# A change to a kernel

A Trainium2 kernel in Tile for eight cores. Each change is traced through the code before it is run; then its result is given, and at the end why.

## The inputs

From the reference program:

~~~python
D_MODEL = 1024
BATCH = 1
SEQ = 2048
DEPTH = 1
CONV_CH = D_MODEL // 4
CONV_GROUPS = 4
CONV_WIDTH = 31
RET_VDIM = 64
RET_KDIM = RET_VDIM // 2
RET_HEADS = (3 * D_MODEL // 8) // RET_VDIM
RET_CHUNK = 128
ATT_HDIM = 64
ATT_HEADS = (3 * D_MODEL // 8) // ATT_HDIM
DILATED_BRANCHES = ((128, 1), (512, 4), (2048, 16))
ATT_BLOCK = 128
N_BUCKETS = 32
MAX_DISTANCE = 2048
D_FF = 4 * D_MODEL
EPS = 1e-6
ROPE_BASE = 10000.0
NEG_INF = -1e30
RET_W = RET_HEADS * RET_VDIM
ATT_W = ATT_HEADS * ATT_HDIM
MIX_W = CONV_CH + RET_W + ATT_W
IN_SIZES = (2 * CONV_CH, RET_HEADS * RET_KDIM, RET_HEADS * RET_KDIM, RET_W, RET_W, ATT_W, ATT_W, ATT_W)
IN_W = sum(IN_SIZES)
IN_SPLITS = [sum(IN_SIZES[:i + 1]) for i in range(len(IN_SIZES) - 1)]
kernel_name = "hybrid_conv_retention_dilated_attn"
F32 = jnp.float32
_drawn_inputs = setup_float32
def setup_float32(seed: int = 0) -> dict:
    key = jax.random.key(0)
    ks = jax.random.split(key, 15)
    nrm = lambda k, shape: jax.random.normal(k, shape, F32)
    return {
        "x": nrm(ks[0], (BATCH, SEQ, D_MODEL)),
        "norm1_g": 1.0 + 0.02 * nrm(ks[1], (DEPTH, D_MODEL)),
        "w_in": nrm(ks[2], (DEPTH, D_MODEL, IN_W)) * D_MODEL ** -0.5,
        "conv_w": nrm(ks[3], (DEPTH, CONV_WIDTH, CONV_CH)) * CONV_WIDTH ** -0.5,
        "conv_b": 0.02 * nrm(ks[4], (DEPTH, CONV_CH)),
        "conv_g": 1.0 + 0.02 * nrm(ks[5], (DEPTH, CONV_CH)),
        "ret_g": 1.0 + 0.02 * nrm(ks[6], (DEPTH, RET_W)),
        "q_g": 1.0 + 0.02 * nrm(ks[7], (DEPTH, ATT_HDIM)),
        "k_g": 1.0 + 0.02 * nrm(ks[8], (DEPTH, ATT_HDIM)),
        "w_out": nrm(ks[9], (DEPTH, MIX_W, D_MODEL)) * MIX_W ** -0.5,
        "norm2_g": 1.0 + 0.02 * nrm(ks[10], (DEPTH, D_MODEL)),
        "w_ff1": nrm(ks[11], (DEPTH, D_MODEL, D_FF)) * D_MODEL ** -0.5,
        "w_ff2": nrm(ks[12], (DEPTH, D_FF, D_MODEL)) * D_FF ** -0.5,
        "rel_bias": 0.1 * nrm(ks[13], (N_BUCKETS, ATT_HEADS)),
    }
def setup_float32(seed=0):
    import zlib
    import numpy as np
    out = dict(_drawn_inputs(seed))
    spreads = {}
    factors = {'norm1_g': 3.174,
     'conv_b': 19.315,
     'conv_g': 60.84,
     'ret_g': 7.328,
     'q_g': 8.0,
     'k_g': 8.0,
     'norm2_g': 10.65,
     'rel_bias': 23.417}
    for name, (base, spread) in spreads.items():
        noise = np.random.default_rng([zlib.crc32(name.encode()), seed]).standard_normal(out[name].shape)
        drawn = base * np.exp(spread * noise) if base else spread * noise
        out[name] = __import__('jax').numpy.asarray(drawn.astype(out[name].dtype))
    for name, factor in factors.items():
        out[name] = (out[name] * factor).astype(out[name].dtype)
    return out
def setup_inputs():
    return {k: jnp.asarray(v).astype(jnp.bfloat16) for k, v in setup_float32(0).items()}
~~~

## The kernel

This version passes the check below. Parts that the changes do not touch are left out, as marked.

~~~python
import math
import ml_dtypes
import numpy as np
import concourse.bass as bass
from concourse import mybir
BF = mybir.dt.bfloat16
F32 = mybir.dt.float32
AF = mybir.ActivationFunctionType
ALU = mybir.AluOpType
AX = mybir.AxisListType
SEQ, D = 2048, 1024
NEG = -1.0e30
EPS = 1e-6
GROUPS = [list(range(8))]
C_CONV, C_RQ, C_RK, C_RV, C_RG, C_AQ, C_AK, C_AV = 0, 512, 704, 896, 1280, 1664, 2048, 2432
TA, TB, TCP, TD, TE, TN = 0, 384, 896, 1088, 1280, 1536
def input_shard_spec():
    return {}
def _bucket(dist):
    dist = np.asarray(dist)
    nf = np.maximum(dist, 1).astype(np.float32)
    large = 16 + (np.log(nf / np.float32(16)) / np.float32(math.log(2048 / 16)) * np.float32(16)).astype(np.int32)
    large = np.minimum(large, 31)
    return np.where(dist < 16, dist, large)
def _tables():
# ... lines 26 to 41 left out
        for s_ in range(2):
# ... lines 43 to 52 left out
    def put(c, base, dist, dil, ok):
        ok = ok & (dist >= 0) & (dist <= 128)
        b = _bucket(np.clip(dist, 0, 128) * dil)
        for n in range(len(dist)):
            if ok[n]:
                oh[c, b[n], base + n] = 1.0
            else:
                oh[c, 32, base + n] = NEG
# ... lines 61 to 72 left out
    ident = np.eye(128).astype(ml_dtypes.bfloat16)
    mats = np.concatenate([bo, ident], axis=1)
    return cst, dec, oh, mats
def kernel(tc, ins, outs):
    nc = tc.nc
    PE, V, A, G, SP = nc.tensor, nc.vector, nc.scalar, nc.gpsimd, nc.sync
# ... lines 79 to 83 left out
    NCST = cst_np.shape[2]
# ... lines 85 to 92 left out
    with tc.manual_schedule(engines={mybir.EngineType.SP, mybir.EngineType.Pool, mybir.EngineType.PE}), es:
        pp = es.enter_context(tc.sbuf_pool(name="persist", bufs=1))
        ps = es.enter_context(tc.psum_pool(name="ps", bufs=1))
        dr = es.enter_context(tc.tile_pool(name="dr", bufs=1, space=bass.MemoryType.DRAM))
        def mm_ps(shape=None, dt=F32):
            return ps.tile(shape or [128, 512], dt, tag="mm", bufs=2, name="mm")
        def cv_ps():
            return ps.tile([128, 512], F32, tag="cv", bufs=1, name="cv")
        def s_ps():
            return ps.tile([128, 1024], F32, tag="S", bufs=2, name="S")
        def tp_ps(shape):
            return ps.tile(shape, BF, tag="tp", bufs=1, name="tp")
        pid = SP.partition_id()
        vid = V.partition_id()
        A.add_instruction(mybir.InstLoadActFuncSet(act_func_set_id=6, name=nc.get_next_instruction_name(), engine=mybir.EngineType.Activation))
        xsp = pp.tile([128, 2, D], BF, name="xsp")
        wo = pp.tile([128, 8, D], BF, name="wo")
        mixT = pp.tile([128, 8, 256], BF, name="mixT")
        mats = pp.tile([128, 256], BF, name="mats_t")
        bones, ident = mats[:, 0:128], mats[:, 128:256]
        gall = pp.tile([128, 128], F32, name="gall")
        one = pp.tile([128, 1], F32, name="one")
        gal2 = pp.tile([128, 16], F32, name="gal2")
        epst = pp.tile([128, 1], F32, name="epst")
        st_ss = pp.tile([128, 8], F32, name="st_ss")
        st_ln = pp.tile([128, 8], F32, name="st_ln")
        st_r = pp.tile([128, 8], F32, name="st_r")
        junk = pp.tile([128, 512], BF, name="junk")
        junk2 = pp.tile([128, D], BF, name="junk2")
        ep = tc.tile_pool(name="early", bufs=1)
        ea = ep.__enter__()
        wp = tc.tile_pool(name="win", bufs=1, side="right")
        e = wp.__enter__()
        xs = e.tile([128, 2, D], BF, name="xs")
        xh = e.tile([32, D], BF, name="xh")
        cst = e.tile([128, NCST], F32, name="cst_t")
        oh = e.tile([33, TN], BF, tag="oh", name="oh_t")
        vecs = e.tile([128, 128], BF, name="vecs")
        vecs2 = e.tile([32, 128], BF, name="vecs2")
        relx = e.tile([33, 6], BF, name="relx")
# ... lines 133 to 137 left out
        wk = e.tile([128, 8, 384], BF, tag="wA", name="wk")
        wv = e.tile([128, 8, 384], BF, tag="wB", name="wv")
        wr = e.tile([128, 8, 768], BF, name="wr")
        wq = e.tile([128, 8, 384], BF, name="wq")
        wcv = e.tile([128, 8, 512], BF, name="wcv")
        decT = e.tile([128, 6, 128], BF, name="decT")
        def rows(dst, r0, n, ap):
            G.dma_start(out=dst[r0:r0 + n, :], in_=ap.rearrange("o (r f) -> (o r) f", f=128))
        for t in range(2):
            SP.dma_start(out=xs[:, t, :], in_=x_d[bass.ds(pid * 256 + 128 * t, 128), :])
        SP.dma_start(out=xh[:], in_=x_d[bass.ds(((pid + 7) % 8) * 256 + 224, 32), :])
        SP.dma_start(out=cst[:], in_=cst_d[bass.ds(pid, 1), :, :].rearrange("o p c -> (o p) c"))
        SP.dma_start(out=wk[:], in_=w_in[:, :, C_AK:C_AK + 384])
# ... lines 151 to 157 left out
        for r, n in ((8, "q_g"), (9, "k_g")):
            G.dma_start(out=vecs[r:r + 1, :].rearrange("o (two f) -> o two f", two=2), in_=ins[n][:, :].unsqueeze(1).to_broadcast([1, 2, 64]))
        G.dma_start(out=relx[0:32, :], in_=ins["rel_bias"][:, :])
        G.dma_start(out=vecs[32:94, :], in_=ins["conv_w"][0].rearrange("t (r f) -> (t r) f", f=128))
# ... lines 162 to 165 left out
        T = ea.tile([128, 1280, 6], BF, name="T")
        bdA = e.tile([128, 2, 4, 64], BF, name="bdA")
        bdB = e.tile([64, 2, 2, 64], BF, name="bdB")
# ... lines 169 to 171 left out
        def rstd(ss, ln, r):
            n = ss.shape[0]
            A.activation(ln, ss, AF.Ln, bias=epst[0:n, :])
            A.activation(r, ln, AF.Exp, scale=-0.5)
        def bc(ap, n):
            return ap.unsqueeze(2).to_broadcast([ap.shape[0], ap.shape[1], n])
        def sig(src, n, tag):
            ex = e.tile([128, 512], F32, tag="sig", bufs=3, name="sig")[:, 0:n]
            V.tensor_scalar(ex, src, -43.0, None, op0=ALU.max)
            A.activation(ex, ex, AF.Exp, scale=-1.0)
            A.activation(ex, ex, AF.Ln, bias=one[:])
            A.activation(ex, ex, AF.Exp, scale=-1.0)
            return ex
        V.memset(junk[:], 0.0)
        warm = mm_ps()
        for n in range(18):
            PE.matmul(warm[:], lhsT=junk[:, 0:128], rhs=junk[:, 0:512], start=True, stop=True)
        h, hh = xs, xh
        hT = e.tile([128, 8, 288], BF, name="hT")
        A.activation(junk2[:], xs[:, 0, :], AF.Square, scale=1.0 / 32, accum_out=st_ss[:, 0:1])
        rstd(st_ss[:, 0:1], st_ln[:, 0:1], st_r[:, 0:1])
        A.activation(junk2[:], xs[:, 1, :], AF.Square, scale=1.0 / 32, accum_out=st_ss[:, 1:2])
        rstd(st_ss[:, 1:2], st_ln[:, 1:2], st_r[:, 1:2])
        V.tensor_scalar(h[:, 0, :], xs[:, 0, :], st_r[:, 0:1], None, op0=ALU.mult)
        A.activation(junk2[0:32, :], xh[:], AF.Square, scale=1.0 / 32, accum_out=st_ss[0:32, 2:3])
        rstd(st_ss[0:32, 2:3], st_ln[0:32, 2:3], st_r[0:32, 2:3])
        V.tensor_scalar(h[:, 1, :], xs[:, 1, :], st_r[:, 1:2], None, op0=ALU.mult)
        V.tensor_scalar(hh[:], xh[:], st_r[0:32, 2:3], cst[0:32, 0:1], op0=ALU.mult, op1=ALU.mult)
        gtp = tp_ps([128, 128])
        PE.transpose(gtp[:], vecs[:], ident)
        V.tensor_copy(gall[:], gtp[:])
        kg8 = e.tile([128, 1], F32, name="kg8")
        V.tensor_scalar(kg8[:], gall[:, 8:9], 0.125, None, op0=ALU.mult)
        for k2 in range(4):
            tp = (tp_ps if k2 % 2 else lambda sh: mm_ps(sh, BF))([128, 2, 288])
            for k in range(2):
                kk = 2 * k2 + k
                for t in range(2):
                    PE.transpose(tp[:, k, 32 + 128 * t:160 + 128 * t], h[:, t, 128 * kk:128 * kk + 128], ident)
                PE.transpose(tp[:, k, 0:32], hh[:, 128 * kk:128 * kk + 128], ident[0:32, 0:32])
            V.tensor_scalar(hT[:, 2 * k2, :], tp[:, 0, :], gall[:, 2 * k2:2 * k2 + 1], None, op0=ALU.mult)
            A.activation(hT[:, 2 * k2 + 1, :], tp[:, 1, :], AF.Copy, scale=gall[:, 2 * k2 + 1:2 * k2 + 2])
        hTh = [hT[:, k, 32:288] for k in range(8)]
        hTp = [hT[:, k, 32:288].rearrange("p (j a r) -> p r a j", j=16, a=4) for k in range(8)]
        bt = mm_ps()
        for n in range(12):
            PE.matmul(bt[:, 6 * n:6 * n + 6], lhsT=oh[:, 128 * n:128 * n + 128], rhs=relx[:], start=True, stop=True)
        bts = e.tile([128, 12, 6], BF, name="bts")
        V.tensor_copy(bts[:].rearrange("p n h -> p (n h)"), bt[:, 0:72])
        kvall = e.tile([128, 8, 128], BF, name="kvall")
        kall = ea.tile([128, 8, 768], BF, name="kall")
        vall = dr.tile([SEQ, 384], BF, name="vall")
        dgs = []
        def diag(cb):
            dg = e.tile([128, 31, 128], BF, tag=("dg", "wB")[cb], name="dg")
            wrow = gall[:, 32:94].rearrange("p (t r) -> p t r", r=2)[:, :, cb]
            G.affine_select(dg[:], bc(wrow, 128), pattern=[[0, 31], [-1, 128]], compare_op=ALU.is_equal, fill=0.0, base=0, channel_multiplier=1)
            dgs.append(dg)
        diag(0)
        ccx = tc.collective(replica_groups=GROUPS, shared_outs=[kall[:], vall[:], kvall[:]], sems=3)
        cc = ccx.__enter__()
        def qk_proj(w):
            pq = s_ps()
            for b in range(3):
                for k in range(8):
                    PE.matmul(pq[:, 256 * b:256 * b + 256], lhsT=w[:, k, 128 * b:128 * b + 128], rhs=hTp[k], start=k == 0, stop=k == 7)
            sq = e.tile([128, 768], BF, tag="sq", bufs=1, name="sq")
            A.activation(sq[:, 0:512], pq[:, 0:512], AF.Square)
            A.activation(sq[:, 512:768], pq[:, 512:768], AF.Square)
            return pq, sq
        def qk_norm(st, dst, g, rev):
            pq, sq = st
            res = None
            for c0, n in ((0, 512), (512, 256)):
                pm = mm_ps()
                PE.matmul(pm[:, 0:n], lhsT=bones, rhs=sq[:, c0:c0 + n], start=True, stop=True)
                ln = e.tile([128, 512], F32, tag="sig", bufs=3, name="qln")
# ... lines 249 to 254 left out
        hc = e.tile([128, 2, 288], BF, name="hc")
        def glu_mm(cb):
            pg = s_ps()
            for half in (1, 0):
                for k in range(8):
                    PE.matmul(pg[:, 512 * half:512 * half + 288], lhsT=wcv[:, k, 256 * half + 128 * cb:256 * half + 128 * cb + 128], rhs=hT[:, k, :], start=k == 0, stop=k == 7)
            ex = sig(pg[:, 512:800], 288, "c")
            V.tensor_tensor(hc[:, cb, :], pg[:, 0:288], ex, op=ALU.mult)
        conv_st, conv_q = {}, []
        def conv_gen():
            for cb in range(2):
# ... lines 266 to 270 left out
                cv = e.tile([128, 256], F32, tag="cvb", bufs=2, name="cvb")
                A.activation(cv[:], pc[:, 0:256], AF.Identity, bias=gal2[:, 8 + cb:9 + cb])
                sq = e.tile([128, 256], BF, tag="csq", bufs=2, name="csq")
# ... lines 274 to 276 left out
        conv_it = conv_gen()
        def conv(n):
            for _ in range(n):
                next(conv_it, None)
        def conv_norm(cb):
            cv, sq = conv_st[cb]
            pm = mm_ps()
            PE.matmul(pm[:, 0:256], lhsT=bones, rhs=sq[:], start=True, stop=True)
            ln = e.tile([128, 512], F32, tag="sig", bufs=3, name="qln")[:, 0:256]
            A.activation(ln, pm[:, 0:256], AF.Ln, bias=epst[:])
            A.activation(ln, ln, AF.Exp, scale=-0.5)
            V.scalar_tensor_tensor(cv[:], in0=cv[:], scalar=gal2[:, 10 + cb:11 + cb], in1=ln, op0=ALU.mult, op1=ALU.mult)
            ex = sig(cv[:], 256, "c2")
            G.tensor_tensor(mixT[:, cb, :].rearrange("p (r n) -> p n r", r=4), cv[:].rearrange("p (n r) -> p n r", r=4), ex.rearrange("p (n r) -> p n r", r=4), op=ALU.mult)
        def tm(w, c0, n, t):
            pq = mm_ps()
            for k in range(8):
                PE.matmul(pq[:, 0:n], lhsT=hTh[k][:, 128 * t:128 * t + 128], rhs=w[:, k, c0:c0 + n], start=k == 0, stop=k == 7)
            return pq
        kT = ea.tile([128, 3, 256], BF, name="kT")
        qT = ea.tile([128, 3, 256], BF, name="qT")
        vh = ea.tile([128, 2, 384], BF, name="vh")
# ... lines 299 to 311 left out
        tbl = dr.tile([TN, 6], BF, name="tbl")
        SP.dma_start(out=tbl[:].rearrange("(n p) h -> p n h", p=128), in_=bts[:])
        wrg = e.tile([128, 8, 384], BF, tag="wA", name="wrg")
# ... lines 315 to 317 left out
        def skew(r0, n, col, width, off, dims):
            SP.dma_start(
                out=T[r0:r0 + n, col:col + width, :].rearrange("p w h -> p (w h)"),
                in_=bass.AP(tt, off * 6, dims + [[1, 6 * width]]))
        def skews(i):
            if i < 2:
                for rl in range(2):
                    skew(64 * rl, 64, 896 * i, 128, TA + 3 - 2 * i - rl, [[24, 4], [96, 16]])
                    skew(64 * rl, 64, 896 * i + 128, 256, TB + 3 - 2 * i - rl, [[24, 4], [96, 16]])
            else:
                for rl in range(2):
                    skew(64 * rl, 64, 384, 128, TCP, [[6, 4], [24, 16]])
                    skew(64 * rl, 64, 512, 128, TD, [[6, 4], [24, 16]])
                    for a in range(4):
                        skew(64 * rl + 16 * a, 16, 640 + 128 * (1 - a % 2), 128, TE, [[6, 16]])
# ... lines 333 to 335 left out
        rot = e.tile([128, 2, 2, 192], BF, name="rot")
        qd = e.tile([128, 2, 192], BF, name="qd")
        kd = e.tile([128, 2, 192], BF, name="kd")
        rv = e.tile([128, 2, 384], BF, name="rv")
        sg = e.tile([128, 2, 384], F32, name="sg")
        def rotary(t, pq):
            src = pq[:, 0:384].rearrange("p (h i) -> p h i", h=12)
            s4 = pq[:, 0:384].rearrange("p (h i two) -> p h i two", h=12, two=2)
            C = cst[:, 1 + 32 * t:33 + 32 * t].unsqueeze(1).to_broadcast([128, 12, 32])
            S = cst[:, 65 + 32 * t:97 + 32 * t].rearrange("p (i two) -> p i two", two=2)
            a = e.tile([128, 12, 32], F32, tag="rota", bufs=1, name="rota")
            b = e.tile([128, 12, 16, 2], F32, tag="rotb", bufs=1, name="rotb")
            V.tensor_tensor(a[:], src, C, op=ALU.mult)
            for two in range(2):
                V.tensor_tensor(b[:, :, :, two], s4[:, :, :, 1 - two], S[:, :, two].unsqueeze(1).to_broadcast([128, 12, 16]), op=ALU.mult)
            V.tensor_tensor(rot[:, t].rearrange("p w f -> p (w f)"), a[:].rearrange("p h i -> p (h i)"), b[:].rearrange("p h i two -> p (h i two)"), op=ALU.add)
            V.tensor_tensor(kd[:, t, :].rearrange("p (h i) -> p h i", h=6), rot[:, t, 1, :].rearrange("p (h i) -> p h i", h=6), bc(cst[:, 129:135], 32), op=ALU.mult)
        def qdec(t):
            G.tensor_tensor(qd[:, t, :].rearrange("p (h i) -> p h i", h=6), rot[:, t, 0, :].rearrange("p (h i) -> p h i", h=6), bc(cst[:, 135:141], 32), op=ALU.mult)
# ... lines 355 to 371 left out
        kvs = e.tile([128, 2, 128], F32, name="kvs")
# ... lines 373 to 375 left out
        kvc = e.tile([128, 128], BF, name="kvc")
        for s_ in range(2):
# ... lines 378 to 386 left out
        rTa = e.tile([128, 2, 3, 128], BF, name="rTa")
        rTb = e.tile([64, 2, 3, 128], BF, name="rTb")
        def rtrans(t):
            tp = (tp_ps if t else lambda sh: mm_ps(sh, BF))([128, 6, 128])
            for n, src in enumerate((rot[:, t, 0, :], rot[:, t, 1, :], qd[:, t, :])):
                PE.transpose(tp[:, n, :], src[:, 0:128], ident)
                PE.transpose(tp[0:64, 3 + n, :], src[:, 128:192], ident)
            V.tensor_copy(rTa[:, t], tp[:, 0:3])
            A.copy(rTb[:, t], tp[0:64, 3:6])
        scT = e.tile([128, 2, 6, 128], BF, tag="oh", name="scT")
        def scores(q):
            hs = [q, q + 4] if q < 2 else [q]
            pc = mm_ps()
            for n, hd in enumerate(hs):
                for t in range(2):
                    src = rTa if hd < 4 else rTb
                    rr = slice(32 * q, 32 * q + 32)
                    PE.matmul(pc[:, 256 * n + 128 * t:256 * n + 128 * t + 128], lhsT=src[rr, t, 1, :], rhs=src[rr, t, 0, :], start=True, stop=True)
            for n, hd in enumerate(hs):
                V.tensor_tensor(scT[:, :, hd, :], pc[:, 256 * n:256 * n + 256].rearrange("p (t i) -> p t i", t=2), decT[:, hd, :].unsqueeze(1).to_broadcast([128, 2, 128]), op=ALU.mult)
# ... lines 407 to 409 left out
        v16 = ea.tile([128, 16, 384], BF, name="v16")
        v4 = ea.tile([128, 2, 4, 384], BF, name="v4")
        v1 = ea.tile([128, 384], BF, name="v1")
        SP.dma_start(out=v1[:], in_=vall[bass.ds(prv * 256 + 128, 128), :])
        SP.dma_start(out=v4[:, 0].rearrange("p r f -> p (r f)"), in_=vall[bass.ds(pblk * 512, 512), :].rearrange("(j r) f -> j (r f)", r=4))
        SP.dma_start(out=v4[:, 1].rearrange("p r f -> p (r f)"), in_=vall[bass.ds(blk * 512, 512), :].rearrange("(j r) f -> j (r f)", r=4))
        SP.dma_start(out=v16[:].rearrange("p r f -> p (r f)"), in_=vall[:].rearrange("(j r) f -> j (r f)", r=16))
        def states():
            tmp = e.tile([128, 8, 128], F32, tag="pfx", name="pfx")
            G.tensor_tensor(tmp[:].rearrange("p r (s f) -> p (r s) f", s=2), kvall[:].rearrange("p r (s f) -> p (r s) f", s=2), bc(cst[:, 141:157], 64), op=ALU.mult)
            G.tensor_tensor(tmp[:, 0:4, :], tmp[:, 0:4, :], tmp[:, 4:8, :], op=ALU.add)
            G.tensor_tensor(tmp[:, 0:2, :], tmp[:, 0:2, :], tmp[:, 2:4, :], op=ALU.add)
            stt = e.tile([128, 2, 128], F32, name="stt")
            G.tensor_tensor(stt[:, 0, :], tmp[:, 0, :], tmp[:, 1, :], op=ALU.add)
            for s_ in range(2):
                V.scalar_tensor_tensor(stt[:, 1, 64 * s_:64 * s_ + 64], in0=stt[:, 0, 64 * s_:64 * s_ + 64], scalar=cst[:, 157 + s_:158 + s_], in1=kvs[:, 0, 64 * s_:64 * s_ + 64], op0=ALU.mult, op1=ALU.add)
            for q in range(4):
                rr = slice(32 * q, 32 * q + 32)
                V.tensor_copy(bdA[rr, :, q, :], stt[rr, :, 0:64])
                if q < 2:
                    V.tensor_copy(bdB[rr, :, q, :], stt[rr, :, 64:128])
        ro = e.tile([128, 2, 384], BF, name="ro")
        def gate_mm(t):
            pg = tm(wrg, 0, 384, t)
            ex = sig(pg[:, 0:384], 384, "g")
            V.tensor_tensor(sg[:, t, :], pg[:, 0:384], ex, op=ALU.mult)
        def ret_out(t):
            po = mm_ps()
            for hd in range(6):
                PE.matmul(po[:, 64 * hd:64 * hd + 64], lhsT=scT[:, t, hd, :], rhs=rv[:, t, 64 * hd:64 * hd + 64], start=hd == 0, stop=False, skip_group_check=True)
            PE.matmul(po[:, 0:256], lhsT=rTa[:, t, 2, :], rhs=bdA[:, t].rearrange("p q f -> p (q f)"), start=False, stop=False, skip_group_check=True)
            PE.matmul(po[:, 256:384], lhsT=rTb[:, t, 2, :], rhs=bdB[:, t].rearrange("p q f -> p (q f)"), start=False, stop=True, skip_group_check=True)
            sq = e.tile([128, 384], F32, tag="rsq", bufs=1, name="rsq")
            A.activation(sq[:], po[:, 0:384], AF.Square, scale=0.125)
            rs = e.tile([128, 3, 6], F32, tag="rs", bufs=2, name="rs")
            V.tensor_reduce(rs[:, 0, :], sq[:].rearrange("p (h f) -> p h f", h=6), axis=AX.X, op=ALU.add)
            rstd(rs[:, 0, :], rs[:, 1, :], rs[:, 2, :])
            G.tensor_tensor(sg[:, t, :].rearrange("p (h f) -> p h f", h=6), sg[:, t, :].rearrange("p (h f) -> p h f", h=6), bc(rs[:, 2, :], 64), op=ALU.mult)
            V.tensor_tensor(ro[:, t, :], po[:, 0:384], sg[:, t, :], op=ALU.mult)
        def ret_T():
            tp = tp_ps([128, 3, 256])
            for b in range(3):
                for t in range(2):
                    PE.transpose(tp[:, b, 128 * t:128 * t + 128], ro[:, t, 128 * b:128 * b + 128], ident)
            for b in range(3):
                V.tensor_scalar(mixT[:, 2 + b, :].rearrange("p (r n) -> p n r", r=4), tp[:, b, :].rearrange("p (n r) -> p n r", r=4), gal2[:, 12 + b:13 + b], None, op0=ALU.mult)
        ao = ea.tile([128, 2, 384], BF, name="ao")
        nm = ea.tile([128, 12], F32, name="nm")
        sm = ea.tile([128, 12], F32, name="sm")
        rc = ea.tile([128, 12], F32, name="rc")
        kv_ = kall[:].rearrange("p r (b t) -> p r b t", b=3)
        st_P, st_T = {}, {}
        def att_s(u):
            i, hd = divmod(u, 6)
            pr, b = slice(64 * (hd % 2), 64 * (hd % 2) + 64), hd // 2
            o1, o4, o16 = (0, 384, 640) if i == 0 else (512, 0, 256)
            S = s_ps()
            lq = qT[pr, b, 128 * i:128 * i + 128]
            PE.matmul(S[:, o1 + 128:o1 + 384], lhsT=lq, rhs=kT[pr, b, :].rearrange("p (r a j) -> p j a r", r=4, a=4), start=True, stop=True)
            PE.matmul(S[:, o1:o1 + 128], lhsT=lq, rhs=k1_[pr, b, :].rearrange("p (r a j) -> p j a r", r=4, a=4)[:, 8:16], start=True, stop=True)
            for pc_ in range(2):
                for rl in range(2):
                    r = 2 * i + rl
                    PE.matmul(S[64 * rl:64 * rl + 64, o4 + 128 * pc_:o4 + 128 * pc_ + 128], lhsT=qT[pr, b, 64 * r:64 * r + 64],
                              rhs=k4_[pr, pc_, :, b, 64 * r:64 * r + 64].rearrange("p R (a j) -> p R j a", a=4), start=True, stop=True)
            for g in range(4):
                c0 = 128 * i + 32 * g
                k0 = 128 * i + 64 * (g // 2) + 32 * (1 - g % 2)
                PE.matmul(S[32 * g:32 * g + 32, o16:o16 + 256], lhsT=qT[pr, b, c0:c0 + 32],
                          rhs=kv_[pr, :, b, k0:k0 + 32].rearrange("p R (s j) -> p s R j", s=2), start=True, stop=True)
            return S
        def att_red(u, S):
            i, hd = divmod(u, 6)
            ns = ea.tile([128, 896], F32, tag="ns", bufs=2, name="ns")
            V.tensor_tensor_reduce(out=ns[:], in0=S[:, 0:896], in1=T[:, 384 * i:384 * i + 896, hd], scale=-1.0, scalar=3.0e38, op0=ALU.add, op1=ALU.min, accum_out=nm[:, u:u + 1])
            return ns
        def att_exp(u, ns):
            P = ea.tile([128, 896], BF, tag="P", bufs=3, name="P")
            A.activation(P[:], ns[:], AF.Exp, bias=nm[:, u:u + 1], scale=-1.0, accum_out=sm[:, u:u + 1])
            st_P[u] = P
        def att_t(u):
            P = st_P[u]
            tp = tp_ps([128, 7, 128])
            for n in range(7):
                PE.transpose(tp[:, n, :], P[:, 128 * n:128 * n + 128], ident)
            return tp
        def att_pt(u, tp):
            PTa = ea.tile([128, 5, 128], BF, tag="PTa", bufs=2, name="PTa")
            PTb = ea.tile([128, 2, 128], BF, tag="PTb", bufs=2, name="PTb")
            A.copy(PTa[:], tp[:, 0:5])
            V.tensor_copy(PTb[:], tp[:, 5:7])
            st_T[u] = [PTa[:, n, :] for n in range(5)] + [PTb[:, n, :] for n in range(2)]
        def step(u, nc_=0):
            S = att_s(u + 2) if u + 2 < 12 else None
            conv(nc_)
            tp = att_t(u) if 0 <= u < 12 else None
            ns = att_red(u + 2, S) if S is not None else None
            if tp is not None:
                att_pt(u, tp)
            if ns is not None:
                att_exp(u + 2, ns)
            if u >= 1:
                att_v(u - 1)
        def att_v(u):
            i, hd = divmod(u, 6)
            c1, c4, c16 = (0, 3, 5) if i == 0 else (4, 0, 2)
            PT = st_T[u]
            V.reciprocal(rc[:, u:u + 1], sm[:, u:u + 1])
            po = mm_ps()
            f = slice(64 * hd, 64 * hd + 64)
            PE.matmul(po[:, 0:64], lhsT=PT[c1], rhs=v1[:, f], start=True, stop=False, skip_group_check=True)
            for n in range(2):
                PE.matmul(po[:, 0:64], lhsT=PT[c1 + 1 + n], rhs=vh[:, n, f], start=False, stop=False, skip_group_check=True)
            for n in range(2):
                for rl in range(2):
                    PE.matmul(po[64 * rl:64 * rl + 64, 0:64], lhsT=PT[c4 + n][:, 64 * rl:64 * rl + 64], rhs=v4[:, n, 2 * i + rl, f], start=False, stop=False, skip_group_check=True)
            for s_ in range(2):
                for g in range(4):
                    rho = 4 * (2 * (1 - g % 2) + s_) + 2 * i + g // 2
                    PE.matmul(po[32 * g:32 * g + 32, 0:64], lhsT=PT[c16 + s_][:, 32 * g:32 * g + 32], rhs=v16[:, rho, f], start=False, stop=s_ == 1, skip_group_check=True)
            V.tensor_scalar(ao[:, i, f], po[:, 0:64], rc[:, u:u + 1], None, op0=ALU.mult)
            if hd == 5:
                tp = tp_ps([128, 3, 128])
                for b in range(3):
                    PE.transpose(tp[:, b, :], ao[:, i, 128 * b:128 * b + 128], ident)
                for rl in range(2):
                    dst = mixT[:, 5:8, 128 * i + 64 * rl:128 * i + 64 * rl + 64].rearrange("p b (j a) -> p b a j", a=4)
                    src = tp[:, :, 64 * rl:64 * rl + 64][:, :, ::-1].rearrange("p b (a j) -> p b a j", a=4)
                    if rl:
                        A.copy(dst, src)
                    else:
                        V.tensor_copy(dst, src)
        k4 = ea.tile([128, 2, 2, 768], BF, name="k4")
        k1 = ea.tile([128, 1, 768], BF, name="k1")
        for pc_, base in ((0, (vid // 2 + 3) % 4), (1, vid // 2)):
            V.tensor_copy(k4[:, pc_], kall[:, bass.ds(base * 2, 2), :])
        V.tensor_copy(k1[:], kall[:, bass.ds((vid + 7) % 8, 1), :])
        k4_ = k4[:].rearrange("p c r (b t) -> p c r b t", b=3)
        k1_ = k1[:].rearrange("p o (b t) -> p (o b) t", b=3)
        SP.dma_start(out=wo[:], in_=w_out)
        for r in range(4):
            SP.dma_start(out=xsp[64 * (r % 2):64 * (r % 2) + 64, r // 2, :], in_=x_d[bass.ds(pid * 256, 256), :].rearrange("(n r) d -> r n d", r=4)[r])
        gate_mm(0)
        gate_mm(1)
        states()
        fill = {
            0: lambda: (rtrans(0), rtrans(1)),
            1: lambda: (scores(0), scores(1)),
            2: lambda: (scores(2), scores(3)),
            3: lambda: conv_norm(0),
            4: lambda: ret_out(0),
            5: lambda: ret_out(1),
            7: ret_T,
            8: lambda: conv_norm(1),
        }
        for u in range(-2, 9):
            step(u, (7 if u < 2 else 5))
            if u in fill:
                fill[u]()
        wp.__exit__(None, None, None)
        mp = es.enter_context(tc.tile_pool(name="mid", bufs=1, side="right", reuse_waits="tile"))
        x2 = mp.tile([128, 2, D], F32, name="x2")
        h2 = mp.tile([128, 2, D], BF, name="h2")
        h2T = mp.tile([128, 8, 256], BF, name="h2T")
        w2p = es.enter_context(tc.tile_pool(name="w2a", bufs=1, side="right", reuse_waits="tile"))
        w1p = tc.tile_pool(name="w1", bufs=1, side="right", reuse_waits="tile")
        w1q = w1p.__enter__()
        w1, w2 = [], []
        slots = [w1q.tile([128, 8, 512], BF, name=f"w1_{j}") for j in range(8)]
        for j, q in enumerate((0, 4, 5, 6, 3, 7, 1, 2)):
            SP.dma_start(out=slots[q][:], in_=w_ff1[:, :, 512 * j:512 * j + 512])
            w1.append(slots[q])
        for j in range(3):
            t_ = w2p.tile([128, 4, 1024], BF, name=f"w2_{j}")
            (SP.dma_start(out=t_[:], in_=w_ff2[:, 4 * j:4 * j + 4, :]))
            w2.append(t_)
        def outproj(t, hf):
            pr_ = mm_ps()
            cs = slice(512 * hf, 512 * hf + 512)
            for k in range(8):
                PE.matmul(pr_[:], lhsT=mixT[:, k, 128 * t:128 * t + 128], rhs=wo[:, k, cs], start=k == 0, stop=k == 7)
            V.tensor_tensor(x2[:, t, cs], pr_[:], xsp[:, t, cs], op=ALU.add)
            A.copy(h2[:, t, cs], x2[:, t, cs])
        def h2tr(t, hf):
            tp = (tp_ps if hf else lambda sh: mm_ps(sh, BF))([128, 4, 128])
            for k in range(4):
                PE.transpose(tp[:, k, :], h2[:, t, 512 * hf + 128 * k:512 * hf + 128 * k + 128], ident)
            V.tensor_tensor(h2T[:, 4 * hf:4 * hf + 4, 128 * t:128 * t + 128], tp[:], bc(gal2[:, 4 * hf:4 * hf + 4], 128), op=ALU.mult)
        def outproj1(k0, k1_, st=[]):
            if not st:
                st.append(s_ps())
            pr_ = st[0]
            for hf in range(2):
                cs = slice(512 * hf, 512 * hf + 512)
                for k in range(k0, k1_):
                    PE.matmul(pr_[:, cs], lhsT=mixT[:, k, 128:256], rhs=wo[:, k, cs], start=k == 0, stop=k == 7)
                if k1_ == 8:
                    V.tensor_tensor(x2[:, 1, cs], pr_[:, cs], xsp[:, 1, cs], op=ALU.add)
                    A.copy(h2[:, 1, cs], x2[:, 1, cs])
        fill = {9: lambda: outproj(0, 0), 10: lambda: (outproj(0, 1), h2tr(0, 0)), 11: lambda: (outproj1(0, 5), h2tr(0, 1))}
        for u in range(9, 13):
            step(u)
            if u in fill:
                fill[u]()
        outproj1(5, 8)
        for hf in range(2):
            h2tr(1, hf)
        ep.__exit__(None, None, None)
        lp = es.enter_context(tc.tile_pool(name="late", bufs=1, reuse_waits="tile"))
        for j in range(3, 8):
            t_ = lp.tile([128, 4, 1024], BF, name=f"w2_{j}")
            (SP.dma_start(out=t_[:], in_=w_ff2[:, 4 * j:4 * j + 4, :]))
            w2.append(t_)
        for t in range(2):
            A.activation(junk2[:], x2[:, t, :], AF.Square, scale=1.0 / 32, accum_out=st_ss[:, 4 + t:5 + t])
            A.activation(st_ln[:, 4 + t:5 + t], st_ss[:, 4 + t:5 + t], AF.Ln, bias=epst[:])
            A.activation(st_r[:, 4 + t:5 + t], st_ln[:, 4 + t:5 + t], AF.Exp, scale=-1.0)
        act = lp.tile([128, 32, 256], BF, name="act")
        for f2 in range(16):
            pf = mm_ps()
            for n in range(2):
                f = 2 * f2 + n
                for k in range(8):
                    PE.matmul(pf[:, 256 * n:256 * n + 256], lhsT=w1[f // 4][:, k, 128 * (f % 4):128 * (f % 4) + 128], rhs=h2T[:, k, :], start=k == 0, stop=k == 7)
            rl_ = lp.tile([128, 512], F32, tag="relu", bufs=2, name="relu")
            A.activation(rl_[:], pf[:], AF.Relu)
            V.tensor_tensor(act[:, 2 * f2:2 * f2 + 2, :].rearrange("p f t -> p (f t)"), rl_[:], rl_[:], op=ALU.mult)
        w1p.__exit__(None, None, None)
        op_ = es.enter_context(tc.tile_pool(name="outp", bufs=1, side="right", reuse_waits="tile"))
        pieces = [(0, 0, 512), (0, 512, 512), (1, 0, 512), (1, 512, 256), (1, 768, 256)]
        ost = [op_.tile([128, p[2]], BF, name=f"ost{n}") for n, p in enumerate(pieces)]
        og = [op_.tile([128, 8, p[2]], BF, name=f"og{n}") for n, p in enumerate(pieces)]
        with tc.collective(replica_groups=GROUPS, shared_outs=[o[:] for o in og], sems=len(pieces)) as cc:
            for n, (t, c0, w) in enumerate(pieces):
                po = s_ps()
                cs = slice(c0, c0 + w)
                for f in range(32):
                    PE.matmul(po[:, 0:w], lhsT=act[:, f, 128 * t:128 * t + 128], rhs=w2[f // 4][:, f % 4, cs], start=f == 0, stop=f == 31)
                V.scalar_tensor_tensor(ost[n][:], in0=po[:, 0:w], scalar=st_r[:, 4 + t:5 + t], in1=x2[:, t, cs], op0=ALU.mult, op1=ALU.add)
                inc = cc.remote_dma_broadcast_einops(og[n][:], ost[n][:], remote_sem=cc.sems[n], repeat="R p f -> S p R f")
                cc.wait_inc(cc.sems[n], inc, acquire=[og[n][:]])
                for rl in range(2):
                    SP.dma_start(out=out_v[2 * t + rl][:, :, cs], in_=og[n][64 * rl:64 * rl + 64])
~~~

## The check

Each version is built for the chip and then run in the instruction-level simulator with its race detector on. The run must end, and the outputs must be finite and agree with the reference within bounds. A version can fail by a data race, a semaphore race, a deadlock, NaN or inf, wrong values, a read of memory that it has not written, or a refusal by the build. The simulator fills memory that was never written with NaN and refuses most reads of bytes that still belong to an earlier tile. Tile gives a tile its slot at its first write; tiles of one tag take their slots in the order in which the code first writes them, while other ready work may be reordered; a deadlock over slots is found when the kernel is built.

## Change 1, to the kernel above

~~~diff
--- before.py
+++ after.py
@@ -117,8 +117,7 @@
         st_ss = pp.tile([128, 8], F32, name="st_ss")
         st_ln = pp.tile([128, 8], F32, name="st_ln")
         st_r = pp.tile([128, 8], F32, name="st_r")
-        junk = pp.tile([128, 512], BF, name="junk")
-        junk2 = pp.tile([128, D], BF, name="junk2")
+        junk = pp.tile([128, 64], BF, name="junk")
         ep = tc.tile_pool(name="early", bufs=1)
         ea = ep.__enter__()
         wp = tc.tile_pool(name="win", bufs=1, side="right")
@@ -185,15 +184,15 @@
         V.memset(junk[:], 0.0)
         warm = mm_ps()
         for n in range(18):
-            PE.matmul(warm[:], lhsT=junk[:, 0:128], rhs=junk[:, 0:512], start=True, stop=True)
+            PE.matmul(warm[:], lhsT=junk[:, 0:1].to_broadcast([128, 128]), rhs=junk[:, 0:1].to_broadcast([128, 512]), start=True, stop=True)
         h, hh = xs, xh
         hT = e.tile([128, 8, 288], BF, name="hT")
-        A.activation(junk2[:], xs[:, 0, :], AF.Square, scale=1.0 / 32, accum_out=st_ss[:, 0:1])
+        A.activation(mixT[:, 0:4, :].rearrange("p k t -> p (k t)"), xs[:, 0, :], AF.Square, scale=1.0 / 32, accum_out=st_ss[:, 0:1])
         rstd(st_ss[:, 0:1], st_ln[:, 0:1], st_r[:, 0:1])
-        A.activation(junk2[:], xs[:, 1, :], AF.Square, scale=1.0 / 32, accum_out=st_ss[:, 1:2])
+        A.activation(mixT[:, 0:4, :].rearrange("p k t -> p (k t)"), xs[:, 1, :], AF.Square, scale=1.0 / 32, accum_out=st_ss[:, 1:2])
         rstd(st_ss[:, 1:2], st_ln[:, 1:2], st_r[:, 1:2])
         V.tensor_scalar(h[:, 0, :], xs[:, 0, :], st_r[:, 0:1], None, op0=ALU.mult)
-        A.activation(junk2[0:32, :], xh[:], AF.Square, scale=1.0 / 32, accum_out=st_ss[0:32, 2:3])
+        A.activation(mixT[0:32, 0:4, :].rearrange("p k t -> p (k t)"), xh[:], AF.Square, scale=1.0 / 32, accum_out=st_ss[0:32, 2:3])
         rstd(st_ss[0:32, 2:3], st_ln[0:32, 2:3], st_r[0:32, 2:3])
         V.tensor_scalar(h[:, 1, :], xs[:, 1, :], st_r[:, 1:2], None, op0=ALU.mult)
         V.tensor_scalar(hh[:], xh[:], st_r[0:32, 2:3], cst[0:32, 0:1], op0=ALU.mult, op1=ALU.mult)
@@ -459,86 +458,85 @@
         rc = ea.tile([128, 12], F32, name="rc")
         kv_ = kall[:].rearrange("p r (b t) -> p r b t", b=3)
         st_P, st_T = {}, {}
-        def att_s(u):
-            i, hd = divmod(u, 6)
-            pr, b = slice(64 * (hd % 2), 64 * (hd % 2) + 64), hd // 2
+        def att_s(p):
+            i, b = divmod(p, 3)
+            Ss = [s_ps(), s_ps()]
             o1, o4, o16 = (0, 384, 640) if i == 0 else (512, 0, 256)
-            S = s_ps()
-            lq = qT[pr, b, 128 * i:128 * i + 128]
-            PE.matmul(S[:, o1 + 128:o1 + 384], lhsT=lq, rhs=kT[pr, b, :].rearrange("p (r a j) -> p j a r", r=4, a=4), start=True, stop=True)
-            PE.matmul(S[:, o1:o1 + 128], lhsT=lq, rhs=k1_[pr, b, :].rearrange("p (r a j) -> p j a r", r=4, a=4)[:, 8:16], start=True, stop=True)
+            rows_ = [(S, slice(64 * n, 64 * n + 64)) for n, S in enumerate(Ss)]
+            for S, pr in rows_:
+                PE.matmul(S[:, o1 + 128:o1 + 384], lhsT=qT[pr, b, 128 * i:128 * i + 128], rhs=kT[pr, b, :].rearrange("p (r a j) -> p j a r", r=4, a=4), start=True, stop=True)
+            for S, pr in rows_:
+                PE.matmul(S[:, o1:o1 + 128], lhsT=qT[pr, b, 128 * i:128 * i + 128], rhs=k1_[pr, b, :].rearrange("p (r a j) -> p j a r", r=4, a=4)[:, 8:16], start=True, stop=True)
             for pc_ in range(2):
-                for rl in range(2):
-                    r = 2 * i + rl
-                    PE.matmul(S[64 * rl:64 * rl + 64, o4 + 128 * pc_:o4 + 128 * pc_ + 128], lhsT=qT[pr, b, 64 * r:64 * r + 64],
-                              rhs=k4_[pr, pc_, :, b, 64 * r:64 * r + 64].rearrange("p R (a j) -> p R j a", a=4), start=True, stop=True)
-            for g in range(4):
-                c0 = 128 * i + 32 * g
-                k0 = 128 * i + 64 * (g // 2) + 32 * (1 - g % 2)
-                PE.matmul(S[32 * g:32 * g + 32, o16:o16 + 256], lhsT=qT[pr, b, c0:c0 + 32],
-                          rhs=kv_[pr, :, b, k0:k0 + 32].rearrange("p R (s j) -> p s R j", s=2), start=True, stop=True)
-            return S
-        def att_red(u, S):
-            i, hd = divmod(u, 6)
-            ns = ea.tile([128, 896], F32, tag="ns", bufs=2, name="ns")
-            V.tensor_tensor_reduce(out=ns[:], in0=S[:, 0:896], in1=T[:, 384 * i:384 * i + 896, hd], scale=-1.0, scalar=3.0e38, op0=ALU.add, op1=ALU.min, accum_out=nm[:, u:u + 1])
-            return ns
-        def att_exp(u, ns):
-            P = ea.tile([128, 896], BF, tag="P", bufs=3, name="P")
-            A.activation(P[:], ns[:], AF.Exp, bias=nm[:, u:u + 1], scale=-1.0, accum_out=sm[:, u:u + 1])
-            st_P[u] = P
+                for S, pr in rows_:
+                    for rl in range(2):
+                        r = 2 * i + rl
+                        PE.matmul(S[64 * rl:64 * rl + 64, o4 + 128 * pc_:o4 + 128 * pc_ + 128], lhsT=qT[pr, b, 64 * r:64 * r + 64],
+                                  rhs=k4_[pr, pc_, :, b, 64 * r:64 * r + 64].rearrange("p R (a j) -> p R j a", a=4), start=True, stop=True)
+            for S, pr in rows_:
+                for g in range(4):
+                    c0 = 128 * i + 32 * g
+                    k0 = 128 * i + 64 * (g // 2) + 32 * (1 - g % 2)
+                    PE.matmul(S[32 * g:32 * g + 32, o16:o16 + 256], lhsT=qT[pr, b, c0:c0 + 32],
+                              rhs=kv_[pr, :, b, k0:k0 + 32].rearrange("p R (s j) -> p s R j", s=2), start=True, stop=True)
+            return Ss
+        def att_soft(p, Ss):
+            for n in range(2):
+                u = 2 * p + n
+                i, hd = divmod(u, 6)
+                ns = ea.tile([128, 896], F32, tag="ns", bufs=2, name="ns")
+                V.tensor_tensor_reduce(out=ns[:], in0=Ss[n][:, 0:896], in1=T[:, 384 * i:384 * i + 896, hd], scale=-1.0, scalar=3.0e38, op0=ALU.add, op1=ALU.min, accum_out=nm[:, u:u + 1])
+                P = ea.tile([128, 896], BF, tag="P", bufs=4, name="P")
+                A.activation(P[:], ns[:], AF.Exp, bias=nm[:, u:u + 1], scale=-1.0, accum_out=sm[:, u:u + 1])
+                st_P[u] = P
         def att_t(u):
-            P = st_P[u]
-            tp = tp_ps([128, 7, 128])
+            tp = tp_ps([128, 7, 128]) if u % 2 == 0 else mm_ps([128, 7, 128], BF)
             for n in range(7):
-                PE.transpose(tp[:, n, :], P[:, 128 * n:128 * n + 128], ident)
-            return tp
-        def att_pt(u, tp):
-            PTa = ea.tile([128, 5, 128], BF, tag="PTa", bufs=2, name="PTa")
-            PTb = ea.tile([128, 2, 128], BF, tag="PTb", bufs=2, name="PTb")
-            A.copy(PTa[:], tp[:, 0:5])
-            V.tensor_copy(PTb[:], tp[:, 5:7])
-            st_T[u] = [PTa[:, n, :] for n in range(5)] + [PTb[:, n, :] for n in range(2)]
-        def step(u, nc_=0):
-            S = att_s(u + 2) if u + 2 < 12 else None
-            conv(nc_)
-            tp = att_t(u) if 0 <= u < 12 else None
-            ns = att_red(u + 2, S) if S is not None else None
-            if tp is not None:
-                att_pt(u, tp)
-            if ns is not None:
-                att_exp(u + 2, ns)
-            if u >= 1:
-                att_v(u - 1)
-        def att_v(u):
-            i, hd = divmod(u, 6)
+                PE.transpose(tp[:, n, :], st_P[u][:, 128 * n:128 * n + 128], ident)
+            PT = ea.tile([128, 7, 128], BF, tag="PT", bufs=4, name="PT")
+            if u % 2:
+                A.copy(PT[:], tp[:])
+            else:
+                V.tensor_copy(PT[:], tp[:])
+            st_T[u] = PT
+        def att_v(p):
+            po = mm_ps()
+            i, b = divmod(p, 3)
             c1, c4, c16 = (0, 3, 5) if i == 0 else (4, 0, 2)
-            PT = st_T[u]
-            V.reciprocal(rc[:, u:u + 1], sm[:, u:u + 1])
-            po = mm_ps()
-            f = slice(64 * hd, 64 * hd + 64)
-            PE.matmul(po[:, 0:64], lhsT=PT[c1], rhs=v1[:, f], start=True, stop=False, skip_group_check=True)
-            for n in range(2):
-                PE.matmul(po[:, 0:64], lhsT=PT[c1 + 1 + n], rhs=vh[:, n, f], start=False, stop=False, skip_group_check=True)
-            for n in range(2):
-                for rl in range(2):
-                    PE.matmul(po[64 * rl:64 * rl + 64, 0:64], lhsT=PT[c4 + n][:, 64 * rl:64 * rl + 64], rhs=v4[:, n, 2 * i + rl, f], start=False, stop=False, skip_group_check=True)
-            for s_ in range(2):
-                for g in range(4):
-                    rho = 4 * (2 * (1 - g % 2) + s_) + 2 * i + g // 2
-                    PE.matmul(po[32 * g:32 * g + 32, 0:64], lhsT=PT[c16 + s_][:, 32 * g:32 * g + 32], rhs=v16[:, rho, f], start=False, stop=s_ == 1, skip_group_check=True)
-            V.tensor_scalar(ao[:, i, f], po[:, 0:64], rc[:, u:u + 1], None, op0=ALU.mult)
-            if hd == 5:
-                tp = tp_ps([128, 3, 128])
-                for b in range(3):
-                    PE.transpose(tp[:, b, :], ao[:, i, 128 * b:128 * b + 128], ident)
-                for rl in range(2):
-                    dst = mixT[:, 5:8, 128 * i + 64 * rl:128 * i + 64 * rl + 64].rearrange("p b (j a) -> p b a j", a=4)
-                    src = tp[:, :, 64 * rl:64 * rl + 64][:, :, ::-1].rearrange("p b (a j) -> p b a j", a=4)
-                    if rl:
-                        A.copy(dst, src)
-                    else:
-                        V.tensor_copy(dst, src)
+            V.reciprocal(rc[:, 2 * p:2 * p + 2], sm[:, 2 * p:2 * p + 2])
+            for m in range(2):
+                PT = st_T[2 * p + m]
+                f = slice(64 * (2 * b + m), 64 * (2 * b + m) + 64)
+                o = slice(64 * m, 64 * m + 64)
+                PE.matmul(po[:, o], lhsT=PT[:, c1, :], rhs=v1[:, f], start=m == 0, stop=False, skip_group_check=True)
+                for n in range(2):
+                    PE.matmul(po[:, o], lhsT=PT[:, c1 + 1 + n, :], rhs=vh[:, n, f], start=False, stop=False, skip_group_check=True)
+                for n in range(2):
+                    for rl in range(2):
+                        PE.matmul(po[64 * rl:64 * rl + 64, o], lhsT=PT[:, c4 + n, 64 * rl:64 * rl + 64], rhs=v4[:, n, 2 * i + rl, f], start=False, stop=False, skip_group_check=True)
+                for s_ in range(2):
+                    for g in range(4):
+                        rho = 4 * (2 * (1 - g % 2) + s_) + 2 * i + g // 2
+                        PE.matmul(po[32 * g:32 * g + 32, o], lhsT=PT[:, c16 + s_, 32 * g:32 * g + 32], rhs=v16[:, rho, f], start=False, stop=s_ == 1, skip_group_check=True)
+            V.tensor_tensor(ao[:, i, 128 * b:128 * b + 128].rearrange("p (m f) -> p m f", m=2), po[:, 0:128].rearrange("p (m f) -> p m f", m=2), bc(rc[:, 2 * p:2 * p + 2], 64), op=ALU.mult)
+        def att_o(i, b):
+            tp = tp_ps([128, 128])
+            PE.transpose(tp[:], ao[:, i, 128 * b:128 * b + 128], ident)
+            dst = mixT[:, 5 + b, 128 * i:128 * i + 128].rearrange("p (rl j a) -> p rl a j", rl=2, a=4)
+            src = tp[:].rearrange("p (rl x) -> p rl x", rl=2)[:, :, ::-1].rearrange("p rl (a j) -> p rl a j", a=4)
+            for rl in range(2):
+                V.tensor_copy(dst[:, rl], src[:, rl])
+        def step(p, between=()):
+            Ss = att_s(p + 1) if p < 5 else None
+            if Ss:
+                att_soft(p + 1, Ss)
+            for f_ in between:
+                f_()
+            if 0 <= p < 6:
+                att_t(2 * p)
+                att_t(2 * p + 1)
+            if p >= 1:
+                att_v(p - 1)
         k4 = ea.tile([128, 2, 2, 768], BF, name="k4")
         k1 = ea.tile([128, 1, 768], BF, name="k1")
         for pc_, base in ((0, (vid // 2 + 3) % 4), (1, vid // 2)):
@@ -552,20 +550,29 @@
         gate_mm(0)
         gate_mm(1)
         states()
-        fill = {
-            0: lambda: (rtrans(0), rtrans(1)),
-            1: lambda: (scores(0), scores(1)),
-            2: lambda: (scores(2), scores(3)),
-            3: lambda: conv_norm(0),
-            4: lambda: ret_out(0),
-            5: lambda: ret_out(1),
-            7: ret_T,
-            8: lambda: conv_norm(1),
-        }
-        for u in range(-2, 9):
-            step(u, (7 if u < 2 else 5))
-            if u in fill:
-                fill[u]()
+        step(-1)
+        conv(5)
+        rtrans(0)
+        conv(3)
+        rtrans(1)
+        conv(4)
+        step(0, [lambda: conv(3), lambda: scores(0), lambda: conv(2)])
+        scores(1)
+        conv(4)
+        step(1, [lambda: scores(2), lambda: conv(2)])
+        scores(3)
+        conv(7)
+        step(2, [lambda: conv_norm(0)])
+        ret_out(0)
+        conv(8)
+        step(3)
+        ret_out(1)
+        conv(8)
+        for b in range(3):
+            att_o(0, b)
+        step(4, [lambda: conv(20)])
+        conv_norm(1)
+        ret_T()
         wp.__exit__(None, None, None)
         mp = es.enter_context(tc.tile_pool(name="mid", bufs=1, side="right", reuse_waits="tile"))
         x2 = mp.tile([128, 2, D], F32, name="x2")
@@ -579,7 +586,7 @@
         for j, q in enumerate((0, 4, 5, 6, 3, 7, 1, 2)):
             SP.dma_start(out=slots[q][:], in_=w_ff1[:, :, 512 * j:512 * j + 512])
             w1.append(slots[q])
-        for j in range(3):
+        for j in range(2):
             t_ = w2p.tile([128, 4, 1024], BF, name=f"w2_{j}")
             (SP.dma_start(out=t_[:], in_=w_ff2[:, 4 * j:4 * j + 4, :]))
             w2.append(t_)
@@ -606,22 +613,27 @@
                 if k1_ == 8:
                     V.tensor_tensor(x2[:, 1, cs], pr_[:, cs], xsp[:, 1, cs], op=ALU.add)
                     A.copy(h2[:, 1, cs], x2[:, 1, cs])
-        fill = {9: lambda: outproj(0, 0), 10: lambda: (outproj(0, 1), h2tr(0, 0)), 11: lambda: (outproj1(0, 5), h2tr(0, 1))}
-        for u in range(9, 13):
-            step(u)
-            if u in fill:
-                fill[u]()
+        step(5)
+        outproj(0, 0)
+        outproj(0, 1)
+        att_o(1, 0)
+        step(6)
+        outproj1(0, 5)
+        att_o(1, 1)
+        h2tr(0, 0)
+        h2tr(0, 1)
+        att_o(1, 2)
         outproj1(5, 8)
         for hf in range(2):
             h2tr(1, hf)
         ep.__exit__(None, None, None)
         lp = es.enter_context(tc.tile_pool(name="late", bufs=1, reuse_waits="tile"))
-        for j in range(3, 8):
+        for j in range(2, 8):
             t_ = lp.tile([128, 4, 1024], BF, name=f"w2_{j}")
             (SP.dma_start(out=t_[:], in_=w_ff2[:, 4 * j:4 * j + 4, :]))
             w2.append(t_)
         for t in range(2):
-            A.activation(junk2[:], x2[:, t, :], AF.Square, scale=1.0 / 32, accum_out=st_ss[:, 4 + t:5 + t])
+            A.activation(xsp[:, t, :], x2[:, t, :], AF.Square, scale=1.0 / 32, accum_out=st_ss[:, 4 + t:5 + t])
             A.activation(st_ln[:, 4 + t:5 + t], st_ss[:, 4 + t:5 + t], AF.Ln, bias=epst[:])
             A.activation(st_r[:, 4 + t:5 + t], st_ln[:, 4 + t:5 + t], AF.Exp, scale=-1.0)
         act = lp.tile([128, 32, 256], BF, name="act")
~~~

### Trace

1. The diff, in order.
 - `junk` shrinks to [128, 64] and `junk2` goes. The warm-up matmuls read `junk[:, 0:1]` broadcast.
 - Three Square activations write their discarded output to `mixT[:, 0:4, :]`.
 - `att_s` takes a head pair and two tiles of tag S. `att_red` and `att_exp` become `att_soft`, with P at 4 buffers.
 - `att_t` alternates tags tp and mm and fills `PT` (4 buffers), replacing PTa and PTb.
 - `att_v` puts two heads in one mm bank. `att_o` transposes one block of `ao` into `mixT`. `step` runs on pairs.
 - The schedule is written out: conv counts, rtrans, scores, ret_out, att_o, ret_T.
 - One w2 tile moves from `w2a` to `late`.
 - The late Square writes to `xsp`.

2. Warm-up. `V.memset(junk[:], 0.0)` writes all 64 columns, and the matmuls read column 0 with step 0. Output is [128, 512] F32, one bank. The Trainium skill's TensorE page lists the fast weight load for column steps from -1,023 to 1,024, and 0 lies inside. The operands are legal and initialized.

3. Does scratch in `mixT` leave wrong data? Four blocks of 256 columns are 1024 contiguous elements, matching `xs[:, 0, :]`. Later, blocks 0 and 1 are wholly rewritten by `conv_norm`, and blocks 2 to 4 by `ret_T`. Blocks 5 to 7 are untouched. The first real reader is `outproj(0, 0)`, after all of these. The overlapping writes are on one tracked tile, so Tile orders them.

4. `xsp` as late scratch: its last readers are the adds into `x2` in `outproj` and `outproj1`. The Square reads `x2[:, t, :]`, which those adds produce, and also overwrites what they read; both dependencies are tracked. The final add uses `x2`, not `xsp`.

5. PSUM room: mm 2 banks, cv 1, S 2×2, tp 1, in all 8. A [128, 7, 128] BF tile is 1792 B and fits the 2048 B mm slot.

6. `att_s` by hand. For p=0: i=0, b=0, o1=0, o4=384, o16=640. Writes are 128:384, 0:128, 384:512, 512:640 and 640:896, none crossing column 512. For p=5: i=1, b=2, writes are 640:896, 512:640, 0:128, 128:256 and 256:512. Does interleaving rows 0–63 and 64–127 put two row tiles in one bank? Head n=0 writes only `Ss[0]` and n=1 only `Ss[1]`, in separate banks. No collision.

7. S slots. `step(-1)` fills both; `att_soft(0)` reads both. `step(0)` calls `att_s(1)`, which waits for those two reductions, and they wait on no later PE work. The last pair is taken in `step(4)`, and `outproj1(0, 5)` takes S afterwards. No cycle.

8. P and PT. In step p, `att_soft(p+1)` makes two P tiles while pair p's two are live: four. The slots reused were pair p-1's, transposed in step p-1. PT: step p makes two while `att_v(p-1)` still needs two: four. Pair p-2 was consumed in step p-1. For p=5 nothing new is scored, pair 5 is transposed and pair 4 applied; p=6 applies pair 5.

9. mm order in step 2: `conv_norm(0)` pm, the transpose of u=5, then `po` of pair 1. Each earlier tile is evacuated by ScalarE or VectorE without needing the third. No cycle.

10. `att_v`: one `start=True` at m=0, output on 128 partitions. This clears bits over the whole bank. The first matmul of m=1 onto columns 64:128 has no start; would it add stale data? The skill's PSUM page says a matmul without first_mm overwrites where the bit is clear, and m=0 set bits only in columns 0:64. It overwrites. Heads: u=2p+m gives hd=2b+m, matching `f`, `T[..., hd]` and row half 64m. The normalization has one PSUM and one SBUF input, [128, 2, 64] on each side.

11. `att_o`: new dst "(rl j a) -> rl a j" with reversed x inside each rl is the old map with b fixed. `att_o(0, b)` follows `step(3)`, which ran `att_v(2)`. `att_o(1, 0)` needs pair 3, applied in `step(4)`; `att_o(1, 1)` needs pair 4, from `step(5)`; `att_o(1, 2)` needs pair 5, from `step(6)`. `outproj1(5, 8)` comes last. All precede their readers.

12. Retention: rtrans(0), rtrans(1), scores 0 to 3, then ret_out(0), ret_out(1), ret_T before the `win` exit. Each producer stands first.

13. Conv counts. Before `conv_norm(0)`, by the printed calls: 5+3+4+3+2+4+2+7 = 30, where the old code had 28+10 = 38 by them. Before `conv_norm(1)`, by the printed calls: 30+8+8+20 = 66, where the old had 63. Is `conv_st[0]` set after 30? If each of 31 taps yields and no conv call precedes, it would not be, and the lookup would fail at build. The yield lines of `conv_gen` are left out, as are stretches that might call `conv`. The question stays open.

14. Space, left side. Persist: 4096+16384+4096+512+512+32+64+32+96+128 = 25952 (before 28896). Early: T 15360, kall 12288, kT/qT/vh 4608, v16 12288, v4 6144, v1 768, ao 1536, small 192, ns 7168, P 7168, PT 7168, k4 6144, k1 1536 = 82368 (before 76992). Left is 108320, up 2432.

15. `win`, with cst at about 640:
 - xs to relx: 4096+2048+640+3072+256+256+32 = 10400
 - wA, wB (dg 7936), wr, wq, wcv, decT: 42240
 - bdA, bdB, hT, kg8, bts, kvall, dg: 16320
 - sig, sq, hc, cvb, csq: 11904
 - rot, qd, kd, rv, sg, rota, rotb: 10752
 - kvs, kvc, rTa, rTb, pfx, stt, ro, rsq, rs: 12736

 The sum is 104352; with the left side 212672 against about 212,800, a little over 100 B spare. A small tile in an unprinted line could break it, but the printed tiles fit.

16. Middle phase: right is 16384+16384+65536 = 98304; total 206624, fits. Keeping three w2 tiles would give 214816, so the move pays for the growth. Late phase: 25952+49152+16384+4096+98304 = 193888, fits. `w2` is still appended in order 0 to 7.

17. Weighing. Slots, banks, indices and producers close. The riskiest new access is the second head's start-less matmul in `po`; the m=0 `start=True` over the bank closes it. Two things remain: the conv advances before `conv_norm(0)`, 30 by the printed calls, and the small margin of step 15. Either would show at build. The forecast is a pass, with a build refusal as the main alternative.

Verdict before the run: it passes the check (chance of passing: 70 in 100).

### Result

The version passed the check.

## Why change 1 passed

A near version was refused by the build:

~~~text
ValueError: Not enough space for pool "w1" with 64 kb per partition, max_allocated=0 in MemoryType.SB. There was 62.0625 kb per partition left
Pool allocated at kernel.py:674
~~~

From that version to this one:

~~~diff
--- before.py
+++ after.py
@@ -587,5 +587,5 @@
             SP.dma_start(out=slots[q][:], in_=w_ff1[:, :, 512 * j:512 * j + 512])
             w1.append(slots[q])
-        for j in range(3):
+        for j in range(2):
             t_ = w2p.tile([128, 4, 1024], BF, name=f"w2_{j}")
             (SP.dma_start(out=t_[:], in_=w_ff2[:, 4 * j:4 * j + 4, :]))
@@ -629,5 +629,5 @@
         ep.__exit__(None, None, None)
         lp = es.enter_context(tc.tile_pool(name="late", bufs=1, reuse_waits="tile"))
-        for j in range(3, 8):
+        for j in range(2, 8):
             t_ = lp.tile([128, 4, 1024], BF, name=f"w2_{j}")
             (SP.dma_start(out=t_[:], in_=w_ff2[:, 4 * j:4 * j + 4, :]))
~~~

With three w2 tiles in `w2a`, the place that overflows is SBUF while `early` is still open and `w1` opens beside it. The change lets `early` grow. P goes from 3 to 4 buffers (+1792 B). PTa and PTb (1280 B and 512 B, two buffers each, 3584 B in all) become PT with four buffers of 1792 B (7168 B, so +3584 B). Losing `junk2` and most of `junk` returns 2944 B. The net is +2432 B.

The line that keeps it right is `for j in range(2):` over `w2p`, with `for j in range(2, 8):` over `lp`: the third 8192 B tile is made only after `ep.__exit__`.

The near version kept three tiles there and was refused: "w1" needs 64 kb and 62.0625 kb were left, 1984 B short. Moving one tile gives 70.0625 kb, so 6.0625 kb remain. Taking 2432 B of growth off the near version's use leaves the earlier kernel 448 B to spare, so its three tiles fitted. The deciding rule, that pools open together must fit one partition, comes from the message.

Order survives: `w2` is still appended 0 to 7. The PSUM risk, the second head's start-less matmuls in `po`, holds by the Trainium skill's PSUM page: m=0's start clears the bank's bits, and m=1's columns overwrite. The simulator pass proves nothing on silicon; a chip run is not run.

The trace in hindsight. The forecast was right. Step 16 decided it: "so the move pays for the growth". Its 214816 B for three tiles is more than fits, by 1984 B in the message's figures. The pass settles that `win` fits. Step 13 left open whether `conv_st[0]` is set before `conv_norm(0)`, since `conv_gen` and stretches that might call `conv` are left out in part; the pass settles that it is. The rest rests on printed lines.

To carry over. When a change adds buffers to a pool that stays open while a later large pool opens, add up the bytes of all pools open at that moment, and check whether tiles moved to a later pool repay the growth.
